# A change to a kernel

A Trainium2 kernel in raw Bass. Each change is traced through the code before it is run; then its result is given, and at the end why.

## The inputs

From the reference program:

~~~python
D_MODEL = 1024
BATCH = 1
SEQ = 1024
DEPTH = 1
CHUNK = 64
RET_HEADS = 8
RET_DQK = 64
RET_DV = 128
SB_HEADS = 8
SB_DH = 64
SB_BLOCK = 128
D_FF = 4 * D_MODEL
ROPE_BASE = 10000.0
EPS = 1e-6
RET_QK = RET_HEADS * RET_DQK
RET_V = RET_HEADS * RET_DV
SB_W = SB_HEADS * SB_DH
IN_SPLITS = (RET_QK, RET_QK, RET_V, RET_V, SB_W, SB_W, SB_W, D_MODEL, D_MODEL)
D_IN = 2 * RET_QK + 2 * RET_V + 3 * SB_W + 2 * D_MODEL
kernel_name = "hybrid_retention_stickbreaking_block"
_drawn_inputs = setup_inputs
def setup_inputs(seed: int = 0) -> dict:
    key = jax.random.key(seed)
    ks = jax.random.split(key, 18)
    nrm = jax.random.normal
    f32 = jnp.float32
    x = nrm(ks[0], (BATCH, SEQ, D_MODEL), f32)
    c = nrm(ks[1], (BATCH, D_MODEL), f32)
    offset = jax.random.randint(ks[2], (BATCH, 1), 0, 256, dtype=jnp.int32) * CHUNK
    positions = (offset + jnp.arange(SEQ, dtype=jnp.int32)[None, :]).astype(jnp.int32)
    ada_w = nrm(ks[3], (DEPTH, D_MODEL, 6 * D_MODEL), f32) * D_MODEL ** -0.5
    ada_b = 0.01 * nrm(ks[4], (DEPTH, 6 * D_MODEL), f32)
    pre_mix_g = 1.0 + 0.02 * nrm(ks[5], (DEPTH, D_MODEL), f32)
    post_mix_g = 1.0 + 0.02 * nrm(ks[6], (DEPTH, D_MODEL), f32)
    pre_ffn_g = 1.0 + 0.02 * nrm(ks[7], (DEPTH, D_MODEL), f32)
    post_ffn_g = 1.0 + 0.02 * nrm(ks[8], (DEPTH, D_MODEL), f32)
    w_in = nrm(ks[9], (DEPTH, D_MODEL, D_IN), f32) * D_MODEL ** -0.5
    ret_gn_g = 1.0 + 0.02 * nrm(ks[10], (DEPTH, RET_V), f32)
    w_ret_branch = nrm(ks[11], (DEPTH, RET_V, D_MODEL), f32) * RET_V ** -0.5
    w_sb_branch = nrm(ks[12], (DEPTH, SB_W, D_MODEL), f32) * SB_W ** -0.5
    w_out = nrm(ks[13], (DEPTH, D_MODEL, D_MODEL), f32) * D_MODEL ** -0.5
    w_ff1 = nrm(ks[14], (DEPTH, D_MODEL, D_FF), f32) * D_MODEL ** -0.5
    w_ff2 = nrm(ks[15], (DEPTH, D_FF, D_MODEL), f32) * D_FF ** -0.5
    return {"x": x, "c": c, "positions": positions, "ada_w": ada_w, "ada_b": ada_b,
            "pre_mix_g": pre_mix_g, "post_mix_g": post_mix_g, "pre_ffn_g": pre_ffn_g,
            "post_ffn_g": post_ffn_g, "w_in": w_in, "ret_gn_g": ret_gn_g,
            "w_ret_branch": w_ret_branch, "w_sb_branch": w_sb_branch, "w_out": w_out,
            "w_ff1": w_ff1, "w_ff2": w_ff2}
def setup_inputs(seed=0):
    import zlib
    import numpy as np
    out = dict(_drawn_inputs(seed))
    spreads = {}
    factors = {'ada_b': 3.199,
     'pre_mix_g': 3.441,
     'post_mix_g': 4.805,
     'pre_ffn_g': 53.121,
     'post_ffn_g': 81.11,
     'ret_gn_g': 60.729}
    for name, (base, spread) in spreads.items():
        noise = np.random.default_rng([zlib.crc32(name.encode()), seed]).standard_normal(out[name].shape)
        drawn = base * np.exp(spread * noise) if base else spread * noise
        out[name] = __import__('jax').numpy.asarray(drawn.astype(out[name].dtype))
    for name, factor in factors.items():
        out[name] = (out[name] * factor).astype(out[name].dtype)
    return out
~~~

## The kernel

This version passes the check below. Parts that the changes do not touch are left out, as marked.

~~~python
import math
from contextlib import ExitStack
import numpy as np
import concourse.bass as bass
from concourse import mybir
P = 128
D = 1024
S = 1024
T = S // P
KC = D // P
HALF = 512
CHUNK = 64
RET_HEADS, RET_DK, RET_DV = 8, 64, 128
SB_HEADS, SB_DH = 8, 64
D_FF = 4 * D
EPS = 1e-6
IN_SPLITS = (512, 512, 1024, 1024, 512, 512, 512, D, D)
PIECE = 2048
RAW = PIECE // 2
STICK_G, STICK_TILES = 2, 16
GATE_G, GATE_TILES = 2, 16
RET_G, RET_TILES = 4, 20
MERGE_G, MERGE_TILES = 4, 8
OUT_G, OUT_TILES = 8, 4
FF_G, FF_TILES = 8, 24
PC_STICK = 0
PC_GATE = PC_STICK + 3 * STICK_G
PC_RET = PC_GATE + 3 * GATE_G
PC_MERGE = PC_RET + 3 * RET_G
PC_OUT = PC_MERGE + 2 * MERGE_G
PC_FF = PC_OUT + OUT_G
PIECES = PC_FF + 4 * FF_G
TL_STICK = 1
TL_GATE = TL_STICK + STICK_G * STICK_TILES
TL_RET = TL_GATE + GATE_G * GATE_TILES
TL_MERGE = TL_RET + RET_G * RET_TILES
TL_OUT = TL_MERGE + MERGE_G * MERGE_TILES
TL_FF = TL_OUT + OUT_G * OUT_TILES
EA_STICK = 16
EA_GATE = EA_STICK + 16 * STICK_G
EA_RET = EA_GATE + 8 * GATE_G
EA_MERGE = EA_RET + 8 * RET_G
EA_OUT = EA_MERGE + 4 * MERGE_G
EA_FF = EA_OUT + OUT_TILES * OUT_G
EV_GATE = 0
EV_RET = EV_GATE + 8 * GATE_G
EV_MERGE = EV_RET + 12 * RET_G
EV_FF = EV_MERGE + 4 * MERGE_G
ADA_V = 8
RAW_STICK = 0
RAW_STICK_IT = 6 + 2 * ADA_V
RAW_GATE = RAW_STICK + STICK_G * RAW_STICK_IT
RAW_RET = RAW_GATE + 6 * GATE_G
RAW_MERGE = RAW_RET + 6 * RET_G
RAW_OUT = RAW_MERGE + 4 * MERGE_G
RAW_FF = RAW_OUT + 2 * OUT_G
C_C, C_PREMIX, C_PREFFN, C_ADAB, C_GN = 0, 8, 16, 24, 72
C_KDEC, C_ROW2, C_ROW, C_CHUNK, C_FREQ, C_END = 80, 88, 96, 104, 108, 140
MIX = [(c, slice(0, S)) for c in range(6)] + [(c, slice(th * HALF, (th + 1) * HALF)) for th in range(2) for c in (6, 7)]
STICK_TILE = ([("q", 0, 0), ("k", 0, 1)] + [("v", t, (2 + t) % 4) for t in range(4)] +
              [("q", 1, 1), ("k", 1, 3)] + [("v", t, 1 + 2 * (t % 2)) for t in range(4, 8)] +
              [("q", 0, 0), ("k", 0, 1), ("q", 1, 1), ("k", 1, 3)])
STICK_BESIDE = ({1: 6, 3: 7, 4: 8, 5: 9, 6: 10, 7: 11}, {3: 14, 7: 15})
ADA_ORDER = (1, 0, 2, 4, 3, 5)
TT = ((0, 0), (1, 0), (0, 1), (1, 1))
class Steps:
    def __init__(self, eng, sem):
        self.eng, self.sem, self.n, self.add = eng, sem, 0, None
    def __call__(self, instruction):
        self.n += 1
        instruction.then_inc(self.sem, 1)
        self.eng.wait_ge(self.sem, self.n if self.add is None else self.add + self.n)
    def enter(self, it, per):
        self.add, self.first, self.per = it * per, self.n, per
    def leave(self, turns):
        assert self.n - self.first == self.per, (self.n - self.first, self.per)
        self.n, self.add = self.first + turns * self.per, None
def build_block(nc, x, wstream, ada, ada_rows, smalls, pos, ident, maskd, dprime, adab, postg, out, m1_dram, mods, x2_dram):
    f32, f32r, bf16, i32 = mybir.dt.float32, mybir.dt.float32r, mybir.dt.bfloat16, mybir.dt.int32
    ALU, ACT = mybir.AluOpType, mybir.ActivationFunctionType
    ds = bass.ds
    ctx = ExitStack()
    with ctx:
        def sem(name):
            return ctx.enter_context(nc.semaphore(name))
        def sb(name, shape, dt, c=ctx):
            return c.enter_context(nc.sbuf_tensor(name, shape, dt))
# ... lines 88 to 95 left out
        ones = sb("ones", [P, 1], f32)
# ... lines 97 to 123 left out
        with ExitStack() as c:
            sbt_hi = sb("sbt_hi", [P, 4, S], f32r, c)
            sbt_lo = sb("sbt_lo", [P, 4, S], f32r, c)
            with ExitStack() as c2:
                qk_hi = sb("qk_hi", [P, 2, S], f32r, c2)
                qk_lo = sb("qk_lo", [P, 2, S], f32r, c2)
                vs = sb("vs", [P, T, 256], f32, c2)
                aT = sb("aT", [P, 2, S], f32, c2)
                sg = sb("sg", [P, 2, S], f32, c2)
                uu = sb("uu", [P, 2, S + 8], f32, c2)
                on = sb("on", [P, P], f32, c2)
                acc = sb("acc", [P, HALF], f32, c2)
                silu_c = sb("silu_c", [P, KC], f32, c2)
                id_b = sb("id_b", [P, P], bf16, c2)
                msk_b = sb("msk_b", [P, P], bf16, c2)
            with ExitStack() as c2:
                m1s = sb("m1s", [P, KC, S], f32, c2)
        with ExitStack() as c:
            r_hi = sb("r_hi", [P, KC, S], f32r, c)
            r_lo = sb("r_lo", [P, KC, S], f32r, c)
            with ExitStack() as c2:
# ... lines 145 to 161 left out
        def halves(ap):
            return ap.rearrange("p (a n) -> p a n", a=2)
        gT = qkT[:, :, :].rearrange("p (h a) n -> p h (a n)", h=2)
        ps = ctx.enter_context(nc.psum_tensor("ps", [P, 8, HALF], f32))
        pg = ps[:, 0:4, :]
        px = ps[:, 4:8, :]
# ... lines 168 to 170 left out
        def norm_bank(u):
            bank = u if u < 7 else 0 if u == 7 else 2 + (u - 8) % 5
            return ps[:, bank, :], 0 if u < 7 else 1 if u == 7 else u - 5 if u < 13 else u - 4
        def at_bank(u):
            first = u % 2 if u < 8 else 0
            return px[:, first:2, :].rearrange("p a n -> p (a n)")
        smalls_in, x_in0, x_in1, c_ready = sem("smalls_in"), sem("x_in0"), sem("x_in1"), sem("c_ready")
        raw_full = [sem("raw_full0"), sem("raw_full1")]
        zero_set = sem("zero_set")
        w_split = sem("w_split")
# ... lines 181 to 183 left out
        ada_acc = sem("ada_acc")
        ada_mm, ada_ev, mods_out = sem("ada_mm"), sem("ada_ev"), sem("mods_out")
# ... lines 186 to 190 left out
        z_done, sg_done, scan_done, a_done = sem("z_done"), sem("sg_done"), sem("scan_done"), sem("a_done")
# ... lines 192 to 210 left out
        def _(sp):
            def load(src, slot, after):
                if after is not None:
                    sp.wait_ge(*after)
                sp.dma_start(raw[:, slot, :], src).then_inc(raw_full[slot], 16)
            sp.dma_start(sm[:, :], smalls[:, :]).then_inc(smalls_in, 16)
            sp.dma_start(pos_i[:, :], pos[:, :]).then_inc(smalls_in, 16)
            sp.dma_start(id_f[:, :], ident[:, :]).then_inc(smalls_in, 16)
            sp.dma_start(msk_f[:, :], maskd[:, :]).then_inc(smalls_in, 16)
            xv = x.rearrange("(t p) d -> p t d", p=P)
            sp.dma_start(xs[:, 0:4, :], xv[:, 0:4, :]).then_inc(x_in0, 16)
            load(wstream[0, :, :], 0, None)
            load(wstream[1, :, :], 1, None)
            sp.dma_start(xs[:, 4:8, :], xv[:, 4:8, :]).then_inc(x_in1, 16)
            for n in range(ADA_V):
                sp.dma_start(ada_s[:, 2 * n:2 * n + 2, :],
                             ada[2 * n:2 * n + 2, :, :].rearrange("k p n -> p k n")).then_inc(ada_in[n], 16)
            load(wstream[2, :, :], 0, (w_split, 2))
            load(wstream[3, :, :], 1, (w_split, 4))
            with sp.Fori(0, STICK_G) as g:
                def weight(j, after):
                    load(wstream[ds(6 * g + j, 1), :, :].rearrange("a p n -> (a p) n"), j % 2, after)
                def ada_half_in(m, after):
                    load(ada_rows[ds(16 * g + m, 1), :, :].rearrange("a p n -> (a p) n"), m % 2, after)
                def row_out(sub, hv):
                    sp.wait_ge(ada_ev, 2 + 4 * g + 2 * sub + hv + 1)
                    sp.dma_start(mods[ds(2 * g + sub, 1), hv * HALF:(hv + 1) * HALF], acc[0:1, :]).then_inc(mods_out, 16)
                for m in range(16):
                    sub, n = divmod(m, 8)
                    if m == 8:
                        for j in (4, 5):
                            weight(j, (ada_acc, 16 * g + 3 + j))
                    if m == 12:
                        for j in (6, 7):
                            weight(j, (ada_acc, 16 * g + 5 + j))
                    after = {0: (w_split, 12 * g + 6), 1: (w_split, 12 * g + 8), 8: (w_split, 12 * g + 10), 9: (w_split, 12 * g + 12),
                             12: (w_split, 12 * g + 14), 13: (w_split, 12 * g + 16)}.get(m, (ada_acc, 16 * g + m - 1))
                    ada_half_in(m, after)
                    if n == 5:
                        row_out(sub, 0)
                    if m == 9:
                        row_out(0, 1)
                for j in (8, 9):
                    weight(j, (ada_acc, 16 * g + 7 + j))
                row_out(1, 1)
            with sp.Fori(PC_GATE + 2, PIECES) as n:
                for slot in range(2):
                    load(wstream[ds(2 * n + slot, 1), :, :].rearrange("a p n -> (a p) n"), slot,
                         (w_split, 4 * n + 2 * slot - 2))
            ov = out.rearrange("(t p) d -> p t d", p=P)
            for t in range(T):
                sp.wait_ge(fin_ready, t + 1)
                sp.dma_start(ov[:, t, :], y[:, t, :]).then_inc(out_done, 16)
            sp.wait_ge(out_done, 16 * T)
        @block.gpsimd
        def _(pool):
            def piece(n, use, slot, free):
                if free is not None:
                    pool.wait_ge(gemm_done, free)
                for h in range(2):
                    part = slice(h * RAW, (h + 1) * RAW)
                    pool.wait_ge(raw_full[h], 16 * use)
                    nc.gpsimd.tensor_tensor(w_hi[:, slot, part], raw[:, h, :], zero[:, 0:1].broadcast_to([P, RAW]), ALU.add).then_inc(w_split, 1)
                    pool.wait_ge(w_split, 4 * n + 2 * h + 1)
                    nc.gpsimd.tensor_tensor(w_lo[:, slot, part], raw[:, h, :], w_hi[:, slot, part].bitcast(f32),
                                            ALU.subtract).then_inc(w_split, 1)
            nc.gpsimd.memset(zero[:, :], 0.0).then_inc(zero_set, 1)
            pool.wait_ge(zero_set, 1)
            piece(0, 1, 0, TL_STICK)
            piece(1, 2, 1, TL_STICK)
            with pool.Fori(0, STICK_G) as g:
                for j, use, slot, free in ((2, 7, 0, 8), (3, 10, 0, 16), (4, 13, 1, 12)):
                    piece(3 * g + j, (RAW_STICK_IT // 2) * g + use, slot, TL_STICK + STICK_TILES * g + free)
            for j, free in ((2, 4), (3, 8), (4, 16), (5, 20)):
                piece(PC_GATE + j, RAW_GATE // 2 + j + 1, j % 2, TL_GATE + free)
            with pool.Fori(0, RET_G // 2) as g:
                for j, slot, free in ((0, 0, 0), (1, 1, 0), (2, 0, 8), (3, 1, 16), (4, 0, 20), (5, 1, 28)):
                    piece(PC_RET + 6 * g + j, RAW_RET // 2 + 6 * g + j + 1, slot,
                          TL_RET + 2 * RET_TILES * g + free)
            with pool.Fori(0, MERGE_G) as g:
                for j, slot, free in ((0, 0, -4), (1, 1, 0)):
# ... lines 292 to 300 left out
        def _(pe):
            def tile(outp, lhs, rhs, chunks, sem=gemm_done):
                for k in range(chunks):
                    (lh, ll), (rh, rl) = lhs(k), rhs(k)
                    nc.tensor.matmul(outp, lh, rh, start=(k == 0), stop=False)
                    nc.tensor.matmul(outp, lh, rl, start=False, stop=False)
                    last = nc.tensor.matmul(outp, ll, rh, start=False, stop=(k == chunks - 1))
                last.then_inc(sem, 1)
            def piece_T(n, slot, xh, xl, free, banks=pg, chunks=KC, cols=256, order=TT, sem=gemm_done):
                pe.wait_ge(w_split, 4 * n + 4)
                for j, (m, th) in enumerate(order):
                    if free(j) is not None:
                        pe.wait_ge(*free(j))
                    tile(banks[:, j % 4, :],
                         lambda k: tuple(w[:, slot, k * cols + m * P:k * cols + (m + 1) * P] for w in (w_hi, w_lo)),
                         lambda k: (xh[:, k, th * HALF:(th + 1) * HALF], xl[:, k, th * HALF:(th + 1) * HALF]),
                         chunks, sem)
            def piece_N(n, slot, xh, xl, free, chunks=KC, cols=256, after=None, tiles=range(T)):
                pe.wait_ge(w_split, 4 * n + 4)
                for t in tiles:
                    if free(t) is not None:
                        pe.wait_ge(*free(t))
                    tile(pg[:, t % 4, 0:cols],
                         lambda k: (xh[:, k, t * P:(t + 1) * P], xl[:, k, t * P:(t + 1) * P]),
                         lambda k: tuple(w[:, slot, k * cols:(k + 1) * cols] for w in (w_hi, w_lo)),
                         chunks)
                    if after:
                        after(t)
            pe.sem_inc(gemm_done, 1)
            pe.wait_ge(smalls_in, 64)
            def x_transposed(u):
                th, c = divmod(u, KC)
                pe.wait_ge(n1_x, 4 * (th + 1))
                bank, left = norm_bank(u)
                if left:
                    pe.wait_ge(ev_act, left)
                for q in range(4):
                    last = nc.tensor.transpose(bank[:, q * P:(q + 1) * P],
                                               xs[:, 4 * th + q, c * P:(c + 1) * P], id_f[:, :])
                last.then_inc(n1_tr, 1)
            for u in range(7):
                x_transposed(u)
            for v in range(2):
                pe.wait_ge(ada_sum, ADA_V * (v + 1))
                for c in range(KC):
                    last = nc.tensor.matmul(px[:, 3, v * KC + c:v * KC + c + 1], sg[:, v, c * P:(c + 1) * P],
                                            ones[:, 0:1], start=True, stop=True)
                last.then_inc(ada_mm, 1)
            for u in range(7, 16):
                x_transposed(u)
            def passes(outp, hi, lo, r_hi_, r_lo_, start, stop):
                nc.tensor.matmul(outp, hi, r_hi_, start=start, stop=False)
                nc.tensor.matmul(outp, hi, r_lo_, start=False, stop=False)
                return nc.tensor.matmul(outp, lo, r_hi_, start=False, stop=stop)
            def stick_pair(g, sub):
                G, base = 2 * g + sub, 32 * g + 16 * sub
                def scores(s):
# ... lines 358 to 363 left out
                    if s >= 2:
                        pe.wait_ge(sg_done, 2 * base + 2 * (s - 1))
                    for o in range(0, w, HALF):
                        n = min(HALF, w - o)
                        bank = pg[:, 2 * h + o // HALF, :]
                        passes(bank[:, 0:n], *(t[rows_, 0, i * P:(i + 1) * P] for t in (qk_hi, qk_lo)),
                               *(t[rows_, 1, o:o + n] for t in (qk_hi, qk_lo)), True, o + n < w)
                    nc.tensor.matmul(bank[:, n - P:n], id_b[:, :], msk_b[:, :], start=False, stop=True).then_inc(z_done, 1)
                def weights_transposed(u):
                    i, first = u // 2, (u % 2 if u < 8 else 0)
                    pe.wait_ge(a_done, base + u + 1)
                    if u >= 8:
                        pe.wait_ge(at_ready, base + u)
                    elif u >= 2:
                        pe.wait_ge(at_ready, base + u - 1)
                    for b in range(i + 1):
                        last = nc.tensor.transpose(px[:, first + b // 4, (b % 4) * P:(b % 4 + 1) * P],
                                                   sg[:, u % 2, b * P:(b + 1) * P], id_f[:, :])
                    last.then_inc(at_tr, 1)
                def times_v(u):
                    i, h = divmod(u, 2)
                    pe.wait_ge(at_ready, base + u + 1)
                    if h == 0 and i:
                        pe.wait_ge(on_ready, 8 * G + i)
                    e = slice((2 * sub + h) * SB_DH, (2 * sub + h + 1) * SB_DH)
                    for b in range(i + 1):
                        last = nc.tensor.matmul(px[:, 2, h * SB_DH:(h + 1) * SB_DH], aT[:, u % 2, b * P:(b + 1) * P],
                                                vs[:, b, e], start=(b == 0), stop=(b == i))
                    if h == 1:
                        last.then_inc(av_done, 1)
                def ada_row(hv):
                    pe.wait_ge(ada_acc, 8 * G + 4 * (hv + 1))
                    nc.tensor.matmul(px[0:1, 3, :], ones[:, 0:1], acc[:, :], start=True, stop=True).then_inc(ada_mm, 1)
                def beside(s, part):
                    if sub == 1 or s < 4:
                        per = 4 if sub == 0 else 2
                        j, first = (6, 14)[sub] + per * s // KC, per * s % KC + per // 2 * part
                        stick_tile(g, j, first, first + per // 2)
                    else:
                        stick_tile(g, 8 + s - 4, 4 * part, 4 * part + 4)
                for s in range(16 + 5):
                    if s < 16:
                        scores(s)
                    if s < 8:
                        beside(s, 0)
                    if 2 <= s < 18:
                        weights_transposed(s - 2)
                    if s < 8:
                        beside(s, 1)
                    if 3 <= s < 19:
                        times_v(s - 3)
                    if s == 5:
                        ada_row(0)
                    if s >= 6 and s % 2 == 0:
                        i = s // 2 - 3
                        pe.wait_ge(on_ready, 8 * G + i + 1)
                        if i == 0:
                            pe.wait_ge(ada_ev, 2 + 2 * G + 1)
                        else:
                            pe.wait_ge(sbt_ready, 16 * G + 2 * i)
                        nc.tensor.transpose(px[:, 3, 0:P], on[:, :], id_f[:, :]).then_inc(on_tr, 1)
                pe.wait_ge(sbt_ready, 16 * G + 16)
                ada_row(1)
            def stick_tile(g, j, k0=0, k1=KC):
                kind, tok, bank = STICK_TILE[j]
                piece = 1 if kind == "v" else 0 if j < 12 else 2
                slot, ea, low = piece % 2, EA_STICK + 16 * g, 8 * g
                if k0 == 0:
                    if j in (0, 2, 12):
                        pe.wait_ge(w_split, 4 * (3 * g + piece) + 4)
                    if j in (0, 2):
                        pe.wait_ge(n1_split, 16 if j == 0 else 32)
                    left = {4: (qk_low, low + 1), 5: (qk_low, low + 2), 6: (ev_act, ea + 6), 7: (ev_act, ea + 4), 8: (qk_low, low + 3),
                            9: (qk_low, low + 4), 10: (ev_act, ea + 9), 11: (ev_act, ea + 10), 14: (qk_low, low + 6)}.get(j)
                    if left:
                        pe.wait_ge(*left)
                for k in range(k0, k1):
                    if kind == "v":
                        l, r_ = ((a[:, k, tok * P:(tok + 1) * P] for a in (a_hi, a_lo)), (w[:, slot, k * 256:(k + 1) * 256] for w in (w_hi, w_lo)))
                    else:
                        m = "qk".index(kind)
                        l, r_ = ((w[:, slot, k * 256 + m * P:k * 256 + (m + 1) * P] for w in (w_hi, w_lo)),
                                 (a[:, k, tok * HALF:(tok + 1) * HALF] for a in (a_hi, a_lo)))
                    last = passes(pg[:, bank, 0:256 if kind == "v" else HALF], *l, *r_, k == 0, k == KC - 1)
                if k1 == KC:
                    last.then_inc(gemm_done, 1)
            with pe.Fori(0, STICK_G) as g:
                for j in range(6):
                    stick_tile(g, j)
                pe.wait_ge(ev_act, EA_STICK + 16 * g + 6)
                stick_pair(g, 0)
                stick_tile(g, 12)
                stick_tile(g, 13)
                pe.wait_ge(qk_low, 8 * g + 6)
                stick_pair(g, 1)
            for g in range(GATE_G):
                ea, ev = EA_GATE + 8 * g, EV_GATE + 8 * g
                n = PC_GATE + 3 * g
                piece_T(n, g % 2, a_hi, a_lo, lambda j: (ev_dve, ev - 3 + j) if g else None)
                piece_T(n + 1, 1 - g % 2, a_hi, a_lo, lambda j: (ev_act, ea + j + 1))
                piece_T(n + 2, g % 2, sbt_hi, sbt_lo, lambda j: (ev_act, ea + j + 5) if j < 4 else (ev_dve, ev + j - 3),
                        chunks=4, cols=HALF, order=tuple((m, th) for m in range(4) for th in range(2)))
            def ret_group(g, sub, it):
                ea, ev = EA_RET + 8 * g, EV_RET + 12 * g
                n = PC_RET + 3 * g
                def qk_transposed(i):
                    pe.wait_ge(rot_done, 8 * g + i + 1)
                    if i >= 2:
                        pe.wait_ge(qkT_ready, 8 * g + i - 1)
                    for m in range(2):
                        last = nc.tensor.transpose(px[:, i % 2, m * P:(m + 1) * P], qk[:, i, m * P:(m + 1) * P], id_f[:, :])
                    last.then_inc(qk_tr, 1)
# ... lines 476 to 478 left out
                def scores(i):
                    pe.wait_ge(qkT_ready, 8 * g + (8 if i == 0 else i + 1))
                    for h in range(2):
                        last = nc.tensor.matmul(s_banks[:, h, :], qkT[64 * h:64 * h + 64, i, P:2 * P],
                                                qkT[64 * h:64 * h + 64, i, 0:P], start=True, stop=True)
                    last.then_inc(s_done, 1)
                def g_steps(lo, hi):
                    for step in range(lo, hi):
                        (m, th), k = TT[step // KC], step % KC
                        out_ = pg[:, step // KC, :]
                        (wh, wl), (xh, xl) = ((a[:, sub, k * 256 + m * P:k * 256 + (m + 1) * P] for a in (w_hi, w_lo)),
                                              (a[:, k, th * HALF:(th + 1) * HALF] for a in (a_hi, a_lo)))
                        nc.tensor.matmul(out_, wh, xh, start=(k == 0), stop=False)
                        nc.tensor.matmul(out_, wh, xl, start=False, stop=False)
                        last = nc.tensor.matmul(out_, wl, xh, start=False, stop=(k == KC - 1))
                        if k == KC - 1:
                            last.then_inc(gemm_done, 1)
                pe.wait_ge(ev_act, ea + 8)
                pe.wait_ge(w_split, 4 * (n + 2) + 4)
                scores(0)
                for i in range(T):
                    if i < T - 1:
                        pe.wait_ge(kdec_done, 8 * g + i + 1)
                        if i:
                            pe.wait_ge(state_done, 7 * g + i)
                        nc.tensor.matmul(kv_bank, qk[:, i, P:2 * P], vr[:, i, :], start=True, stop=True).then_inc(kv_done, 1)
                    g_steps(3 * i, 3 * i + 1)
                    pe.wait_ge(st_ready, 8 * g + i + 1)
# ... lines 507 to 537 left out
            def h2_transposed(u):
                th, c = divmod(u, KC)
                pe.wait_ge(n2_x, 4 * (th + 1))
                if u >= 2:
                    pe.wait_ge(n2_sc, u - 1)
                for q in range(4):
                    src = xb[:, q, c * P:(c + 1) * P] if th else x_lo[:, 2 * q + c // 4, (c % 4) * P:(c % 4 + 1) * P]
                    last = nc.tensor.transpose(px[:, u % 2, q * P:(q + 1) * P], src, id_f[:, :])
                last.then_inc(n2_tr, 1)
            for p in range(OUT_G):
                if p in (0, 4):
                    pe.wait_ge(mix_lo, 8 if p == 0 else 10)
                def after(t):
                    idx = 4 * p + t % 4 - 16
                    if idx >= 8:
                        h2_transposed(idx - 8)
# ... lines 554 to 577 left out
                def hidden(t):
                    if t == 3:
                        pe.wait_ge(ff_lo, 8 * g + 10)
# ... lines 581 to 587 left out
        def _(act):
# ... lines 589 to 612 left out
                def high(j):
                    act.wait_ge(gemm_done, TL_STICK + STICK_TILES * g + j + 1)
                    kind, tok, bank = STICK_TILE[j]
                    if kind == "v":
                        nc.scalar.activation(vs[:, tok, :], pg[:, bank, 0:256], ACT.Copy).then_inc(ev_act, 1)
                    else:
                        nc.scalar.activation(qk_hi[:, "qk".index(kind), tok * HALF:(tok + 1) * HALF], pg[:, bank, :], ACT.Copy,
                                             scale=SB_DH ** -0.5 if kind == "q" else 1.0).then_inc(ev_act, 1)
# ... lines 621 to 701 left out
            def root_mean_square(src, mean, root, sem):
                own(nc.scalar.activation(scratch, src, ACT.Square, scale=D ** -0.5, accum_out=mean))
                nc.scalar.activation(root, mean, ACT.Sqrt, bias=tiny[:, 91:92]).then_inc(sem, 1)
            def square_y(t):
                act.wait_ge(ev_act, EA_OUT + (16 if t < 4 else 29 + t - 4))
                root_mean_square(y[:, t, :], tiny[:, t:t + 1], tiny[:, 16 + t:17 + t], y_root)
            def square_x2(t):
                act.wait_ge(x2_ready, t + 1)
                act.dma_start(x2_dram[:, t, :], y[:, t, :]).then_inc(x2_out, 16)
                root_mean_square(y[:, t, :], tiny[:, 8 + t:9 + t], tiny[:, 24 + t:25 + t], x2_root)
            def scale_h2(u):
                c = u % KC
                act.wait_ge(n2_tr, u + 1)
                if u >= 2:
                    act.wait_ge(n2_split, 2 * (u - 1))
                nc.scalar.activation(gate[:, u % 2, :], px[:, u % 2, :], ACT.Identity, bias=shift2[:, c:c + 1],
                                     scale=scale2[:, c:c + 1]).then_inc(n2_sc, 1)
# ... lines 719 to 744 left out
            for u in range(8, 16):
                scale_h2(u)
            act.dma_start(gtg2[:, :], mods[3:4, :].broadcast_to([P, D])).then_inc(rows2_in, 16)
            act.dma_start(xb[:, 0, :], adab[5:6, :].broadcast_to([P, D])).then_inc(rows2_in, 16)
            act.dma_start(xb[:, 1, :], postg[1:2, :].broadcast_to([P, D])).then_inc(rows2_in, 16)
            def ff_group(g):
                for j in range(8):
                    c, th = j % 4, j // 4
                    act.wait_ge(gemm_done, TL_FF + FF_TILES * g + j + 1)
                    nc.scalar.activation(tmp1[:, j % 2, :], pg[:, j % 4, :], ACT.Relu).then_inc(ev_act, 1)
                    act.wait_ge(ev_act, EA_FF + 8 * g + j + 1)
                    act.wait_ge(ff_lo, 8 * g + j + 1)
                    nc.scalar.activation(tmp2[:, j % 2, :], tmp1[:, j % 2, :], ACT.Square).then_inc(ff_sq, 1)
                    act.wait_ge(ff_sq, 8 * g + j + 1)
                    nc.scalar.activation(f_hi[:, c, th * HALF:(th + 1) * HALF], tmp2[:, j % 2, :], ACT.Copy).then_inc(ff_hi, 1)
# ... lines 760 to 771 left out
        def _(dve):
            own = Steps(dve, dve_own)
            V = nc.vector
# ... lines 775 to 785 left out
            dve.wait_ge(c_ready, 1)
            V.tensor_tensor(silu_c[:, :], silu_c[:, :], sm[:, C_C:C_C + KC], ALU.mult).then_inc(c_ready, 1)
            dve.wait_ge(c_ready, 2)
            def norm_x(th):
                dve.wait_ge(n1_root, th + 1)
                a = 4 * th
                own(V.reciprocal(tiny[:, 24 + a:28 + a], tiny[:, 16 + a:20 + a]))
                for i in range(a, a + 4):
                    V.tensor_scalar(xs[:, i, :], xs[:, i, :], tiny[:, 24 + i:25 + i], None, ALU.mult).then_inc(n1_x, 1)
            norm_x(0)
            for i in range(T):
# ... lines 797 to 806 left out
            pi = float(np.nextafter(np.float32(math.pi), np.float32(0)))
            V.tensor_scalar(ang[:, :, :], ang[:, :, :], pi, -pi, ALU.min, ALU.max).then_inc(ang_ready, 1)
            dve.wait_ge(ang_ready, 1)
            V.scalar_tensor_tensor(angk[:, :, :], ang[:, :, :], -1.0, ang[:, :, :], ALU.mult, ALU.max).then_inc(ang_ready, 1)
            norm_x(1)
            for n in range(2 * ADA_V):
# ... lines 813 to 816 left out
                if k == 0:
                    V.tensor_scalar(sums, ada_s[:, n, :], silu_c[:, 0:1], None, ALU.mult).then_inc(ada_sum, 1)
                else:
                    dve.wait_ge(ada_sum, n)
                    V.scalar_tensor_tensor(sums, ada_s[:, n, :], silu_c[:, k:k + 1], sums, ALU.mult, ALU.add).then_inc(ada_sum, 1)
            dve.wait_ge(ada_mm, 2)
            own(V.tensor_tensor(scale1[:, :], px[:, 3, 0:KC], sm[:, C_ADAB + 8:C_ADAB + 16], ALU.add))
            V.scalar_tensor_tensor(scale1[:, :], scale1[:, :], 1.0, sm[:, C_PREMIX:C_PREMIX + KC], ALU.add, ALU.mult).then_inc(ada_ev, 1)
            V.tensor_tensor(shift1[:, :], px[:, 3, KC:2 * KC], sm[:, C_ADAB:C_ADAB + 8], ALU.add).then_inc(ada_ev, 1)
            for u in range(16):
                th, c = divmod(u, KC)
                cols = slice(th * HALF, (th + 1) * HALF)
                dve.wait_ge(ev_act, u + 1)
                V.tensor_copy(a_hi[:, c, cols], hf[:, u % 2, :]).then_inc(n1_split, 1)
                dve.wait_ge(n1_split, 2 * u + 1)
                V.tensor_tensor(a_lo[:, c, cols], hf[:, u % 2, :], a_hi[:, c, cols].bitcast(f32), ALU.subtract).then_inc(n1_split, 1)
            def ada_step(g, sub, n):
                m, slot = 8 * sub + n, n % 2
                dve.wait_ge(raw_full[slot], 16 * ((RAW_STICK_IT // 2) * g + 3 + m // 2 + max(0, m // 4 - 1)))
                if n % 4:
                    dve.wait_ge(ada_acc, 16 * g + m)
                elif n:
                    dve.wait_ge(mods_out, 64 * g + 32 * sub + 16)
                for e in range(2):
                    k = 2 * (n % 4) + e
                    part = raw[:, slot, e * HALF:(e + 1) * HALF]
                    if e:
                        dve.wait_ge(ada_half, 16 * g + m + 1)
                    if k == 0:
                        last = V.tensor_scalar(acc[:, :], part, silu_c[:, 0:1], None, ALU.mult)
                    else:
                        last = V.scalar_tensor_tensor(acc[:, :], part, silu_c[:, k:k + 1], acc[:, :], ALU.mult, ALU.add)
                    last.then_inc((ada_half, ada_acc)[e], 1)
            def stick_pair(g, sub, low):
                G, base = 2 * g + sub, 32 * g + 16 * sub
                def ada_row(hv):
                    dve.wait_ge(ada_mm, 2 + 2 * G + hv + 1)
                    V.tensor_copy(acc[0:1, :], px[0:1, 3, :]).then_inc(ada_ev, 1)
                for s in range(22):
                    if s == 6:
                        ada_row(0)
                    if s >= 5 and s % 2 == 1 and s <= 19:
                        i = (s - 5) // 2
                        dve.wait_ge(av_done, 8 * G + i + 1)
                        if i:
                            dve.wait_ge(on_tr, 8 * G + i)
                        V.tensor_copy(on[:, :], px[:, 2, 0:P]).then_inc(on_ready, 1)
                    if s >= 7 and s % 2 == 1:
                        i = (s - 7) // 2
                        dve.wait_ge(on_tr, 8 * G + i + 1)
                        hi, lo = (t[:, ds(G, 1), i * P:(i + 1) * P].rearrange("p a n -> p (a n)") for t in (sbt_hi, sbt_lo))
                        V.tensor_copy(hi, px[:, 3, 0:P]).then_inc(sbt_ready, 1)
                        dve.wait_ge(sbt_ready, 16 * G + 2 * i + 1)
                        V.tensor_tensor(lo, px[:, 3, 0:P], hi.bitcast(f32), ALU.subtract).then_inc(sbt_ready, 1)
                    if s < 4:
                        ada_step(g, sub, s)
                    if 9 <= s < 13:
                        ada_step(g, sub, s - 5)
                    if s < 16:
                        w, b = (s // 2 + 1) * P, s % 2
                        prod = uu[:, b, S - w:S][:, ::-1]
                        dve.wait_ge(sg_done, 2 * base + 2 * s + 2)
                        V.tensor_tensor_scan(prod, prod, prod, 1.0, ALU.mult, ALU.bypass).then_inc(scan_done, 1)
                        dve.wait_ge(scan_done, base + s + 1)
                        V.tensor_tensor(sg[:, b, 0:w], sg[:, b, 0:w], uu[:, b, S - w + 1:S + 1], ALU.mult).then_inc(a_done, 1)
                    j = STICK_BESIDE[sub].get(s)
                    if j and STICK_TILE[j][0] != "v":
                        low(j)
                ada_row(1)
                dve.wait_ge(mods_out, 64 * g + 32 * sub + 32)
            with dve.Fori(0, STICK_G) as g:
                def low(j):
                    dve.wait_ge(ev_act, EA_STICK + 16 * g + j + 1)
                    kind, tok, bank = STICK_TILE[j]
                    m, cols = "qk".index(kind), slice(tok * HALF, (tok + 1) * HALF)
                    V.scalar_tensor_tensor(qk_lo[:, m, cols], pg[:, bank, :], 1.0 if m else SB_DH ** -0.5,
                                           qk_hi[:, m, cols].bitcast(f32), ALU.mult, ALU.subtract).then_inc(qk_low, 1)
# ... lines 894 to 901 left out
            own(V.scalar_tensor_tensor(scale2[:, :], scale2[:, :], 1.0, sm[:, C_PREFFN:C_PREFFN + KC], ALU.add, ALU.mult))
            V.tensor_tensor(shift2[:, :], shift2[:, :], sm[:, C_ADAB + 24:C_ADAB + 32], ALU.add).then_inc(cols_ready, 1)
            for g in range(GATE_G):
                for j in range(8):
# ... lines 906 to 910 left out
            def ret_group(g, sub, it):
                tl, ev = TL_RET + RET_TILES * g, EV_RET + 12 * g
                def psum4(i):
                    return pg[:, i % 4, 0:256].rearrange("p (a h d) -> p a h d", a=4, h=2)
                for i in range(T):
# ... lines 916 to 923 left out
                    V.tensor_tensor(dst[:, :, 0, :], dst[:, :, 0, :], tmp[:, :, 0, :], ALU.subtract)
                    V.tensor_tensor(dst[:, :, 1, :], dst[:, :, 1, :], tmp[:, :, 1, :], ALU.add).then_inc(rot_done, 1)
                    dve.wait_ge(rot_done, 8 * g + i + 1)
                for i in range(T):
# ... lines 928 to 935 left out
                def stats(i):
                    dve.wait_ge(o_copied, 8 * g + i + 1)
                    for h in range(2):
                        last = V.bn_stats(st6[:, h, i, :], qk[:, i, h * P:(h + 1) * P])
                    return last
                dve.wait_ge(dp_in[sub], 16 * (it + 1))
                for i in range(T):
# ... lines 943 to 946 left out
                    if i < T - 1:
# ... lines 948 to 950 left out
                        else:
# ... lines 952 to 954 left out
                            V.scalar_tensor_tensor(state[:, i % 2, :], state[:, (i - 1) % 2, :], sm[:, ds(C_CHUNK + g, 1)], kv_bank,
                                                   ALU.mult, ALU.add).then_inc(state_done, 1)
                    if i:
                        stats(i - 1)
# ... lines 959 to 966 left out
                for h in range(2):
                    V.tensor_scalar(tiny[:, 32 + 8 * h:40 + 8 * h], mv[:, h, :, 1], sm[:, ds(C_ROW2 + 2 * g + h, 1)], EPS,
                                    ALU.mult, ALU.add).then_inc(rvar_ready, 1)
                dve.wait_ge(rroot_done, g + 1)
                own(V.reciprocal(tiny[:, 64:80], tiny[:, 48:64]))
# ... lines 972 to 985 left out
                def low(u):
                    th, h = divmod(u, 2)
                    cols = slice(th * HALF, (th + 1) * HALF)
                    dve.wait_ge(r_hi_done, 4 * g + u + 1)
                    hi, lo = (t[:, ds(2 * g + h, 1), cols].rearrange("p a n -> p (a n)") for t in (r_hi, r_lo))
                    V.tensor_tensor(lo, wide[:, u % 2, :], hi.bitcast(f32), ALU.subtract).then_inc(r_lo_done, 1)
# ... lines 992 to 1009 left out
            def merge(g, after=None):
                for j in range(4):
                    m, th = TT[j]
                    cols = slice(th * HALF, (th + 1) * HALF)
                    dst = m1[:, 2 * g + m, cols] if isinstance(g, int) else m1[:, ds(2 * g + m, 1), cols].rearrange("p a n -> p (a n)")
                    dve.wait_ge(gemm_done, TL_MERGE + MERGE_TILES * g + 4 + j + 1)
                    dve.wait_ge(ev_act, EA_MERGE + 4 * g + j + 1)
                    V.tensor_tensor(gate[:, j % 2, :], pg[:, j % 4, :], gate[:, j % 2, :], ALU.mult).then_inc(ev_dve, 1)
                    dve.wait_ge(ev_dve, EV_MERGE + 4 * g + j + 1)
                    V.tensor_tensor(dst, dst, gate[:, j % 2, :], ALU.add).then_inc(gl_mm, 1)
                    if after:
                        after(j)
            def split_mixed(lo, hi):
                for u in range(lo, hi):
                    c, cols = MIX[u]
                    dve.wait_ge(mix_hi, u + 1)
                    V.tensor_tensor(a_lo[:, c, cols], m1[:, c, cols], a_hi[:, c, cols].bitcast(f32), ALU.subtract).then_inc(mix_lo, 1)
# ... lines 1027 to 1034 left out
            def x_tile(t):
                return x_lo[:, 2 * t:2 * t + 2, :] if t < 4 else x_hi[:, 2 * t - 8:2 * t - 6, :] if t < 7 else halves(xb[:, 3, :])
            def add_y(t):
                dve.wait_ge(y_root, t + 1)
                own(V.reciprocal(tiny[:, 32 + t:33 + t], tiny[:, 16 + t:17 + t]))
                own(V.scalar_tensor_tensor(halves(y[:, t, :]), halves(y[:, t, :]), tiny[:, 32 + t:33 + t], gtg1, ALU.mult, ALU.mult))
                if t in (0, 4, 7):
                    dve.wait_ge(*{0: (x_in[0], 64), 4: (x_in[1], 48), 7: (x_in[2], 16)}[t])
                V.tensor_tensor(halves(y[:, t, :]), halves(y[:, t, :]), x_tile(t), ALU.add).then_inc(x2_ready, 1)
            def norm_x2(t):
                dve.wait_ge(x2_root, t + 1)
                dve.wait_ge(x2_ready, t + 1)
                own(V.reciprocal(tiny[:, 40 + t:41 + t], tiny[:, 24 + t:25 + t]))
                if t == 4:
                    dve.wait_ge(gemm_done, TL_FF)
                V.tensor_scalar(halves(xb[:, t - 4, :]) if t >= 4 else x_tile(t), halves(y[:, t, :]),
                                tiny[:, 40 + t:41 + t], None, ALU.mult).then_inc(n2_x, 1)
            def split_h2(u):
                th, c = divmod(u, KC)
                cols = slice(th * HALF, (th + 1) * HALF)
                dve.wait_ge(n2_sc, u + 1)
                V.tensor_copy(r_hi[:, c, cols], gate[:, u % 2, :]).then_inc(n2_split, 1)
                dve.wait_ge(n2_split, 2 * u + 1)
                V.tensor_tensor(r_lo[:, c, cols], gate[:, u % 2, :], r_hi[:, c, cols].bitcast(f32), ALU.subtract).then_inc(n2_split, 1)
# ... lines 1059 to 1070 left out
            def finish(t):
                dve.wait_ge(fin_root, t + 1)
                dve.wait_ge(ev_dve, EV_FF + 16 * (FF_G - 1) + 8 + t + 1)
                own(V.reciprocal(tiny[:, 32 + t:33 + t], tiny[:, 16 + t:17 + t]))
                own(V.scalar_tensor_tensor(y[:, t, :], y[:, t, :], tiny[:, 32 + t:33 + t], gtg2[:, :], ALU.mult, ALU.mult))
                if t % 4 == 0:
                    dve.wait_ge(fin_x2[t // 4], 16)
                x2 = xb[:, t, :] if t < 4 else rl_f[:, t - 4, :]
                V.tensor_tensor(y[:, t, :], y[:, t, :], x2, ALU.add).then_inc(fin_ready, 1)
# ... lines 1080 to 1099 left out
    def tall(w, *cols):
        block = np.concatenate([w[:, a:a + n] for a, n in cols], axis=1)
        return block.reshape(KC, P, 256).transpose(1, 0, 2).reshape(P, PIECE)
    def flat(w, row, col):
        return w[row:row + HALF, col:col + HALF].reshape(4, P, HALF).transpose(1, 0, 2).reshape(P, PIECE)
# ... lines 1105 to 1136 left out
def kernel(x, c, positions, ada_w, ada_b, pre_mix_g, post_mix_g, pre_ffn_g, post_ffn_g,
# ... lines 1138 to 1140 left out
    A = lambda a: np.asarray(a)
# ... lines 1142 to 1165 left out
    args = [nc.dram_tensor(k, v.shape, mybir.dt.from_np(v.dtype), kind="ExternalInput").ap() for k, v in ins.items()]
    args.append(nc.dram_tensor("out", (S, D), mybir.dt.float32, kind="ExternalOutput").ap())
    for name, shape in (("m1_dram", (P, KC, S)), ("mods", (4, D)), ("x2_dram", (P, T, D))):
        args.append(nc.dram_tensor(name, shape, mybir.dt.float32).ap())
# ... lines 1170 to 1173 left out
~~~

## The check

Each version is built for the chip and then run in the instruction-level simulator with its race detector on. The run must end, and the outputs must be finite and agree with the reference within bounds. A version can fail by a data race, a semaphore race, a deadlock, NaN or inf, wrong values, a read of memory that it has not written, or a refusal by the build. The simulator fills memory that was never written with NaN and refuses most reads of bytes that still belong to an earlier tile.

## Change 1, to the kernel above

~~~diff
--- before.py
+++ after.py
@@ -132,7 +132,7 @@
                 sg = sb("sg", [P, 2, S], f32, c2)
                 uu = sb("uu", [P, 2, S + 8], f32, c2)
                 on = sb("on", [P, P], f32, c2)
-                acc = sb("acc", [P, HALF], f32, c2)
+                acc = sb("acc", [P, 2, HALF], f32, c2)
                 silu_c = sb("silu_c", [P, KC], f32, c2)
                 id_b = sb("id_b", [P, P], bf16, c2)
                 msk_b = sb("msk_b", [P, P], bf16, c2)
@@ -234,7 +234,7 @@
                     load(ada_rows[ds(16 * g + m, 1), :, :].rearrange("a p n -> (a p) n"), m % 2, after)
                 def row_out(sub, hv):
                     sp.wait_ge(ada_ev, 2 + 4 * g + 2 * sub + hv + 1)
-                    sp.dma_start(mods[ds(2 * g + sub, 1), hv * HALF:(hv + 1) * HALF], acc[0:1, :]).then_inc(mods_out, 16)
+                    sp.dma_start(mods[ds(2 * g + sub, 1), hv * HALF:(hv + 1) * HALF], acc[0:1, hv, :]).then_inc(mods_out, 16)
                 for m in range(16):
                     sub, n = divmod(m, 8)
                     if m == 8:
@@ -246,7 +246,7 @@
                     after = {0: (w_split, 12 * g + 6), 1: (w_split, 12 * g + 8), 8: (w_split, 12 * g + 10), 9: (w_split, 12 * g + 12),
                              12: (w_split, 12 * g + 14), 13: (w_split, 12 * g + 16)}.get(m, (ada_acc, 16 * g + m - 1))
                     ada_half_in(m, after)
-                    if n == 5:
+                    if n == 7:
                         row_out(sub, 0)
                     if m == 9:
                         row_out(0, 1)
@@ -393,7 +393,7 @@
                         last.then_inc(av_done, 1)
                 def ada_row(hv):
                     pe.wait_ge(ada_acc, 8 * G + 4 * (hv + 1))
-                    nc.tensor.matmul(px[0:1, 3, :], ones[:, 0:1], acc[:, :], start=True, stop=True).then_inc(ada_mm, 1)
+                    nc.tensor.matmul(px[0:1, 3, :], ones[:, 0:1], acc[:, hv, :], start=True, stop=True).then_inc(ada_mm, 1)
                 def beside(s, part):
                     if sub == 1 or s < 4:
                         per = 4 if sub == 0 else 2
@@ -412,6 +412,10 @@
                         beside(s, 1)
                     if 3 <= s < 19:
                         times_v(s - 3)
+                    if sub == 0 and s in (17, 18):
+                        if s == 17:
+                            pe.wait_ge(sg_done, 2 * base + 30)
+                        stick_tile(g, 12 + s - 17)
                     if s == 5:
                         ada_row(0)
                     if s >= 6 and s % 2 == 0:
@@ -452,8 +456,6 @@
                     stick_tile(g, j)
                 pe.wait_ge(ev_act, EA_STICK + 16 * g + 6)
                 stick_pair(g, 0)
-                stick_tile(g, 12)
-                stick_tile(g, 13)
                 pe.wait_ge(qk_low, 8 * g + 6)
                 stick_pair(g, 1)
             for g in range(GATE_G):
@@ -831,27 +833,26 @@
                 dve.wait_ge(n1_split, 2 * u + 1)
                 V.tensor_tensor(a_lo[:, c, cols], hf[:, u % 2, :], a_hi[:, c, cols].bitcast(f32), ALU.subtract).then_inc(n1_split, 1)
             def ada_step(g, sub, n):
+                sums = acc[:, n // 4, :]
                 m, slot = 8 * sub + n, n % 2
                 dve.wait_ge(raw_full[slot], 16 * ((RAW_STICK_IT // 2) * g + 3 + m // 2 + max(0, m // 4 - 1)))
                 if n % 4:
                     dve.wait_ge(ada_acc, 16 * g + m)
-                elif n:
-                    dve.wait_ge(mods_out, 64 * g + 32 * sub + 16)
                 for e in range(2):
                     k = 2 * (n % 4) + e
                     part = raw[:, slot, e * HALF:(e + 1) * HALF]
                     if e:
                         dve.wait_ge(ada_half, 16 * g + m + 1)
                     if k == 0:
-                        last = V.tensor_scalar(acc[:, :], part, silu_c[:, 0:1], None, ALU.mult)
+                        last = V.tensor_scalar(sums, part, silu_c[:, 0:1], None, ALU.mult)
                     else:
-                        last = V.scalar_tensor_tensor(acc[:, :], part, silu_c[:, k:k + 1], acc[:, :], ALU.mult, ALU.add)
+                        last = V.scalar_tensor_tensor(sums, part, silu_c[:, k:k + 1], sums, ALU.mult, ALU.add)
                     last.then_inc((ada_half, ada_acc)[e], 1)
             def stick_pair(g, sub, low):
                 G, base = 2 * g + sub, 32 * g + 16 * sub
                 def ada_row(hv):
                     dve.wait_ge(ada_mm, 2 + 2 * G + hv + 1)
-                    V.tensor_copy(acc[0:1, :], px[0:1, 3, :]).then_inc(ada_ev, 1)
+                    V.tensor_copy(acc[0:1, hv, :], px[0:1, 3, :]).then_inc(ada_ev, 1)
                 for s in range(22):
                     if s == 6:
                         ada_row(0)
@@ -868,10 +869,6 @@
                         V.tensor_copy(hi, px[:, 3, 0:P]).then_inc(sbt_ready, 1)
                         dve.wait_ge(sbt_ready, 16 * G + 2 * i + 1)
                         V.tensor_tensor(lo, px[:, 3, 0:P], hi.bitcast(f32), ALU.subtract).then_inc(sbt_ready, 1)
-                    if s < 4:
-                        ada_step(g, sub, s)
-                    if 9 <= s < 13:
-                        ada_step(g, sub, s - 5)
                     if s < 16:
                         w, b = (s // 2 + 1) * P, s % 2
                         prod = uu[:, b, S - w:S][:, ::-1]
@@ -879,6 +876,8 @@
                         V.tensor_tensor_scan(prod, prod, prod, 1.0, ALU.mult, ALU.bypass).then_inc(scan_done, 1)
                         dve.wait_ge(scan_done, base + s + 1)
                         V.tensor_tensor(sg[:, b, 0:w], sg[:, b, 0:w], uu[:, b, S - w + 1:S + 1], ALU.mult).then_inc(a_done, 1)
+                    if s < 8:
+                        ada_step(g, sub, s)
                     j = STICK_BESIDE[sub].get(s)
                     if j and STICK_TILE[j][0] != "v":
                         low(j)
~~~

### Trace

1. The hunks, in order.
- `acc` grows from `[P, HALF]` to `[P, 2, HALF]`, 2 KiB more per partition.
- SP `row_out` stores `acc[0:1, hv, :]`.
- SP `row_out(sub, 0)` moves from `n == 5` to `n == 7` (`ada_ev`, `mods_out`).
- PE `ada_row` reads `acc[:, hv, :]`.
- PE: tiles 12 and 13 are issued at s = 17, 18 of pair 0, behind `sg_done >= 2*base+30`. `STICK_TILE[12]` is q into `pg` bank 0; tile 13 is k into bank 1.
- PE: the two calls after `stick_pair(g, 0)` are removed.
- DVE `ada_step` uses `sums = acc[:, n // 4, :]`; the `mods_out` wait at n = 4 is removed.
- DVE `ada_row` writes `acc[0:1, hv, :]`.
- DVE: `ada_step` runs at s = 0..7 after the scan, no longer at s = 0..3 and 9..12.

2. Operands. `acc[:, hv, :]` is 128 x 512 fp32 in SBUF and the output stays `px[0:1, 3, :]`, one bank. Half 0 is first written by `tensor_scalar` at n = 0, half 1 at n = 4 (`k == 0`). PE reads half hv after `ada_acc >= 8G + 4(hv+1)`, which follows those writes.

3. The removed `mods_out` wait. It protected row 0 of the single `acc`. Now n = 4 writes half 1, while the store of half 0 reads other bytes. The previous pair's stores of both halves are covered by `dve.wait_ge(mods_out, 64 * g + 32 * sub + 32)` at the end of each pair. That threshold is the full count of all stores issued so far: 32, 64, 96, 128. The next store needs `ada_ev` from the next pair, so no other increment can fill the count.

4. DVE `ada_row(0)` at s = 6 writes `acc[0:1, 0, :]` after `ada_mm >= 2+2G+1`, so the PE read of half 0 is complete. `ada_step` 6 and 7 then touch half 1 only. `ada_row(1)` waits for the second matmul in the same manner.

5. SP order for g = 0, pair 0. m = 0, 1 wait for `w_split` 6, 8. m = 2..7 wait for `ada_acc >= m-1`, which is step m-2 having freed the same `raw` slot. `row_out(0,0)` now follows load 7 and needs `ada_ev >= 3`, given at DVE s = 6. DVE step 6 needs load 6 (`ada_acc >= 5`, from s = 4). Step 7 needs load 7 (`ada_acc >= 6`, from s = 5). Both loads precede the `ada_ev` wait, so there is no cycle.

6. `raw_full` counts. Load order per slot is unchanged. For m = 4 the wait is 16·(3+2) = 80; slot 0 has had weights 0 and 2, then m = 0, 2, 4, which makes five loads. The count agrees. For m = 8 it is 3+4+1 = 8: weights 0, 2, m = 0, 2, 4, 6, weight 4, m = 8.

7. Pair 1, where weights are interleaved with the ada loads. Is step m = 12, now at DVE s = 4, reachable? It needs load 12, which follows `weight(6)`, `weight(7)` (`ada_acc >= 11, 12`, DVE s = 2, 3) and `w_split >= 12g+14`. Piece n increments `w_split` from 4n+1 to 4n+4, so 14 is the first half of piece 3. Pool's loop is `((2, 7, 0, 8), (3, 10, 0, 16), (4, 13, 1, 12))`, so piece 3 (j = 3) has free = 16: `gemm_done >= TL_STICK + 16g + 16` = 17 for g = 0. That count needs all 16 tiles of the group, tile 15 included.

8. When does PE finish tile 15? In `beside` with sub = 1, per = 2 and j = 14 + 2s // 8. Tile 14 spans s = 0..3 and tile 15 spans s = 4..7. The last chunk is `beside(7, 1)`: first = 14 % 8 + 1 = 7, k1 = 8, and there `gemm_done` gets its 17th increment. So piece 3 can be split only after PE reaches s = 7, part 1.

9. What does PE need on the way? At s = 7 the order is `scores(7)`, `beside(7,0)`, `weights_transposed(5)`, `beside(7,1)`. `weights_transposed(5)` has `pe.wait_ge(a_done, base + u + 1)` = 16+6 = 22. That increment comes from DVE's `tensor_tensor` at s = 5 of pair 1. `weights_transposed(4)` at s = 6 needs DVE s = 4, which is issued before the `ada_step` of that iteration and is met.

10. The loop, g = 0, pair 1.
- DVE s = 4, after the scan: `ada_step(0,1,4)`, m = 12, waits for `raw_full[0] >= 16·(3+6+2)` = 176. Slot 0 loads: weights 0, 2, m = 0, 2, 4, 6, weight 4, m = 8, 10, weight 6 make ten, so m = 12 is the eleventh.
- SP holds load 12 at `w_split >= 14`.
- Pool holds piece 3 at `gemm_done >= 17`.
- PE holds before `beside(7,1)` at `a_done >= 22`.
- `a_done` 22 sits at DVE s = 5, behind the wait at s = 4 in the same in-order queue.

In the passing version step m = 12 ran at s = 9, after the scans of s = 5..8. The move closes the cycle, and every wait in it is printed.

11. Is pair 0 blocked likewise, or load 8? Loads 4..7 use only `ada_acc`. Load 8 needs `w_split >= 10`, piece 2, free 8: `gemm_done >= 9` (tile 7, ending at PE s = 3) and weight 4 (`ada_acc >= 7`, now DVE s = 6). Tile 12 waits for `w_split >= 12`, which needs weight 5 after `ada_acc >= 8` (DVE s = 7) and after `row_out(0,0)`. All of this is met before PE s = 17. Load 9 precedes `row_out(0,1)`, and DVE's wait for `mods_out >= 32` is then met.

12. Tile 12 into bank 0 at s = 17. The last h = 0 scores are s = 14, in banks 0 and 1 (w = 1024). `sg_done >= 2·base+30` equals 2 per step for steps 0..14, matching DVE's `2*base + 2*s + 2` at s = 14. `weights_transposed(15)` just before also waits for `a_done >= 16`, which follows `sg_done >= 32`. The score banks are therefore read out. Earlier v tiles 9 and 11 use bank 3, and tiles 8 and 10 use bank 1. The ACT calls of `high` that evacuate them are left out; the `left` table shows waits only up to `ev_act` ea+10, so no order is claimed for tile 10 against tile 13 here.

13. Evacuation of tiles 12 and 13. `high(j)` waits only on `gemm_done` in the printed lines and writes `qk_hi`. The last reader, `scores(15)`, is complete once `sg_done` reaches 32. Where ACT calls `high(12)` is left out. The matmuls target banks 0 and 1 while DVE reads `px` banks 6 and 7, so those banks are distinct.

14. Weighing. Pair 0 of g = 0 shows no fault in the printed lines. A race on bank 1 at tile 13 would come earlier, but it depends on unseen ACT order and is only possible. The cycle of step 10 is certain on every schedule, at pair 1 of the first group: DVE at s = 4, SP at load 12, Pool at piece 3, PE at `weights_transposed(5)`. The forecast is a deadlock.

Verdict before the run: it deadlocks (chance of passing: 2 in 100).

### Result

The version deadlocked.

~~~text
DeadlockException: Deadlock detected!
simulate(): machine quiescent with 14 timeline(s) still parked — deadlock:
  Core 0: DVE waits for SP, SP waits for PL, PL waits for PE, PE waits for DVE.
  The program has branches, so an instruction said to be still to come may never run.
  Core 0: DVE is stuck at I-8401 (TensorScalarPtr, kernel.py:847): raw_full0 (Sem104) is 160 and must be >= 176. SP I-88 (DMACopy, kernel.py:215) adds 16 on each pass of its loop, and SP is stuck in that loop at I-10114; 11 more instructions would add to it.
  Core 0: SP is stuck at I-10114 (FusedRegOps, just before kernel.py:215): w_split (Sem107) is 12 and must be >= 14. PL I-394 (TensorTensor, kernel.py:273) adds 1 on each pass of its loop, and PL is stuck in that loop at I-10128; 107 more instructions would add to it.
  Core 0: PL is stuck at I-10128 (FusedRegOps, just before kernel.py:273): gemm_done (Sem108) is 16 and must be >= 17. PE I-1021 (Matmult, kernel.py:354) adds 1 on each pass of its loop, and PE is stuck in that loop at I-1929; 175 more instructions would add to it.
  Core 0: PE is stuck at I-1929 (Matmult, kernel.py:390): on_ready (Sem141) is 8 and must be >= 9. DVE I-8029 (TensorCopy, kernel.py:864) adds 1 on each pass of its loop, and DVE is stuck in that loop at I-8401; 15 more instruction
~~~

## Trying a fix

Step 10 found the cycle: DVE needs `raw_full0` 176, SP `w_split` 14, Pool `gemm_done` 17. PE parks earlier, in pair 1's `times_v(2)`, at `on_ready` 9, also due at DVE s = 5. Pair 1's steps 4 to 7 must follow DVE s = 6; moving weights would change load counts.

~~~diff
--- before.py
+++ after.py
@@ -877,6 +877,8 @@
                         dve.wait_ge(scan_done, base + s + 1)
                         V.tensor_tensor(sg[:, b, 0:w], sg[:, b, 0:w], uu[:, b, S - w + 1:S + 1], ALU.mult).then_inc(a_done, 1)
-                    if s < 8:
+                    if s < (4 if sub else 8):
                         ada_step(g, sub, s)
+                    if sub and 9 <= s < 13:
+                        ada_step(g, sub, s - 5)
                     j = STICK_BESIDE[sub].get(s)
                     if j and STICK_TILE[j][0] != "v":
~~~

In pair 1 DVE now serves s = 5 and 6 before asking for load 12, so PE finishes tile 15, Pool splits piece 3 and SP issues the load. Pair 0 keeps all eight early steps, and both pairs keep the two halves of `acc`. Load order and `raw_full` counts are untouched. The remaining risk is a hidden race around the early tiles 12 and 13, whose ACT order is partly left out; it looks small. Chance of passing: 88 in 100.

The patched version passed the check.

The run confirms that the cycle is gone and that no further fault shows in the check; the patched version was not run on a chip. This cures the fault. It gives up the early place of pair 1's last four `ada_step` calls, back at s = 9 to 12. The try's "must follow DVE s = 6" is too strong: of DVE's s = 6, the printed PE waits up to the end of tile 15 need only `ada_row(0)` at the head of that iteration. A start at s = 6 after the scan would likely also do; the ACT lines are partly left out, and it was not run.

## Why change 1 failed

The rule comes from the code: each engine passes its printed waits in program order, so no wait may need an instruction placed behind it on the same engine, directly or through other engines. The waits of this cycle also stood in the original kernel. There step m = 12 ran at DVE s = 9, after the DVE work that PE needs to finish tile 15. A chip would hang too, since the waits are unsatisfiable on any schedule (not run).

The trace in hindsight. Steps 7, 8 and 10 decided it for DVE, SP and Pool. The PE edge was misplaced. Step 10, "PE holds before `beside(7,1)` at `a_done >= 22`", and step 14, "PE at `weights_transposed(5)`", are false: PE stops at s = 5 on `on_ready`. Step 9 examined s = 6 and 7 and missed `times_v(2)`; both waits need DVE s = 5, so the cycle stands.

Steps 12 and 13 rested on left-out lines of `scores` and ACT. No race was reported before the deadlock, and the patched version keeps tiles 12 and 13 at s = 17, 18 and passes, so the bank 1 doubt does not show in the simulator; the chip case is not run.

To carry over. When a consumer of a shared load slot is moved earlier in its engine's program, follow its wait through the loader, the slot's previous user and that user's own gate, and check that none needs an instruction now placed behind the moved one. Walk the last engine's waits in order from the earliest step to find where it first stops.
